# Transformer block: gated, state-space and attention mixing, then sixteen routed experts

A Trainium2 kernel in Tile, and a series of changes to it. Each change is traced through the code, then its result is given.

Three mixing branches are projected and combined, an output projection adds the residual, and a router sends each token to experts of 128-row tiles. Matrix products use float32r pairs: `hi` rounds a piece on `act`, `lo` subtracts on `dve` or `pool`, and `mm3` sums three products in PSUM. In the expert loop `T0[n]` and, if needed, `T1[n]` gather rows by index, run `gate_up`, `hid` and `down`, and add into `out`, while weights of later experts are fetched and split. Large tiles share a few tags: `slot` (16), `far` (`FARS`), `raw` (4) and the `local` tag (16). A tag's tiles get slots in code order, each slot coming free after its tile's last reader.

## The inputs

The reference program's inputs, by name, type and shape:

~~~text
x: float32 [1, 1024, 1024]
norm_mix: float32 [1, 1024]
w_in: float32 [1, 1024, 2304]
sgu_norm: float32 [1, 256]
sgu_w: float32 [1, 4, 128, 128]
sgu_b: float32 [1, 4, 128]
s5_lambda_re: float32 [1, 16, 64]
s5_lambda_im: float32 [1, 16, 64]
s5_log_dt: float32 [1, 16]
s5_b_re: float32 [1, 16, 64, 16]
s5_b_im: float32 [1, 16, 64, 16]
s5_c_re: float32 [1, 16, 16, 64]
s5_c_im: float32 [1, 16, 16, 64]
s5_d: float32 [1, 256]
s5_glu_w: float32 [1, 256, 256]
s5_glu_b: float32 [1, 256]
q_norm: float32 [1, 64]
k_norm: float32 [1, 64]
rel_bias: float32 [1, 8, 513]
out_norm: float32 [1, 1024]
w_out: float32 [1, 1024, 1024]
norm_ffn: float32 [1, 1024]
router_group_w: float32 [1, 1024, 4]
router_group_b: float32 [1, 4]
router_expert_w: float32 [1, 4, 1024, 4]
router_expert_b: float32 [1, 4, 4]
w_gate: float32 [1, 16, 1024, 256]
w_up: float32 [1, 16, 1024, 256]
w_down: float32 [1, 16, 256, 1024]
~~~

## The kernel

This version passes the check below. Parts that the changes do not touch are left out, as marked.

~~~python
import concourse.bass as bass
import concourse.tile as tile
from concourse import mybir
F32 = mybir.dt.float32
F32R = mybir.dt.float32r
BF = mybir.dt.bfloat16
I32 = mybir.dt.int32
AF = mybir.ActivationFunctionType
OP = mybir.AluOpType
AX = mybir.AxisListType
PSUM = bass.MemoryType.PSUM
DRAM = bass.MemoryType.DRAM
S = 1024
D = 1024
KD = 8
NT = 8
NH = 8
NG = 16
NE = 16
EPS = 1e-6
BIG = 1e30
MAGIC_I = 1597463007.0
RND = 12582912.0
SLOTS = 16
FARS = 9
FAR = {"xt", "s5c", "bc_in", "bcm", "s5d", "z5_0", "z5_1", "wsr", "wsh", "vn", "vh", "vl", "oa", "sqa", "w1t", "w1",
       "cs", "cst", "zz", "f5", "w2", "tp5", "yT", "sg5", "sq5", "gluw", "oc", "x2", "h2", "hg", "y", "rwd", "nrel", "zer", "vt"}
def trunk(tc, A, dbg=None, upto="all"):
    nc = tc.nc
    pe, dve, act, pool, sp = nc.tensor, nc.vector, nc.scalar, nc.gpsimd, nc.sync
    stack = []
    def enter(cm):
        stack.append(cm)
        return cm.__enter__()
    consts = enter(tc.tile_pool(name="consts", bufs=1))
    slots = enter(tc.tile_pool(name="slots", bufs=1))
    raws = enter(tc.tile_pool(name="raws", bufs=4))
    small = enter(tc.tile_pool(name="small", bufs=4))
    work = enter(tc.tile_pool(name="work", bufs=2))
    dram = enter(tc.tile_pool(name="dram", bufs=1, space=DRAM))
    region = [None]
    def phase(name):
# ... lines 43 to 45 left out
        region[0] = tc.tile_pool(name=name, bufs=1, reuse_waits="tile")
        pl = enter(region[0])
        def get(nm, shape, dt=F32, tag="a", bufs=16):
            return pl.tile(shape, dt, name=nm, tag=tag, bufs=bufs)
        return get
    local = phase("proj")
    psum_cm = tc.tile_pool(name="psum", bufs=1, space=PSUM)
    psum = enter(psum_cm)
    def const(name, shape, dt=F32):
        return consts.tile(shape, dt, name=name)
    def slot(name, shape, dt=F32, far=None):
        far = name in FAR if far is None else far
        return slots.tile(shape, dt, name=name, tag="far" if far else "slot", bufs=FARS if far else SLOTS)
    def raw(name, shape, dt=F32):
        return raws.tile(shape, dt, name=name, tag="raw")
    def big(name, shape, dt=F32):
        return psum.tile(shape, dt, name=name, tag="big", bufs=3)
    def acc(name, shape, dt=F32):
        return psum.tile(shape, dt, name=name, tag="acc", bufs=2)
    def bc(ap, shape):
        return ap.to_broadcast(shape)
    def dump(name, view):
        if dbg is not None and name in dbg:
            sp.dma_start(dbg[name], view)
    side = []
    def tick(n=1):
        while n and side:
            try:
                next(side[0])
                n -= 1
            except StopIteration:
                side.pop(0)
    def f32(ap):
        return ap.bitcast(F32)
    def rsqrt_steps(out, ss, n, mean):
        p = out.shape[0]
        h = small.tile([128, 16], F32, name="rq_h", tag="rq_h")
        a = small.tile([128, 16], F32, name="rq_a", tag="rq_a")
        y = small.tile([128, 16], F32, name="rq_y", tag="rq_y")
# ... lines 85 to 96 left out
    def rsqrt(*args):
        for _ in rsqrt_steps(*args):
            pass
    def split(hi, lo, src, eng_lo=None):
        act.activation(hi, src, AF.Copy)
        (eng_lo or dve).tensor_tensor(lo, src, f32(hi), op=OP.subtract)
    def mm3(out, ah, al, bh, bl, first, last):
        pe.matmul(out, ah, bh, start=first, stop=False)
        pe.matmul(out, ah, bl, start=False, stop=False)
        pe.matmul(out, al, bh, start=False, stop=last)
    x = A["x"].rearrange("b s d -> (b s) d")
    xt = {}
    def load_x(tb):
        t = slot("xt", [128, D])
        sp.dma_start(t, x[tb * 128:(tb + 1) * 128, :])
        return t
# ... lines 113 to 116 left out
    def junk():
        return work.tile([128, D], BF, name="junk", tag="w2")
    def bcast_row(name, src, n):
        t = slot(name, [128, n])
        act.dma_start(t, bass.AP(tensor=src.tensor, offset=src.offset, ap=[[0, 128], [1, n]]))
        return t
# ... lines 123 to 127 left out
    w_in = A["w_in"]
    def load_w(c0, n, far=()):
        his, los = [], []
        per = 1024 // n
        for r in range(KD // per):
            rw = raw("rw", [128, per, n])
            sp.dma_start(rw, w_in[r * per * 128:(r + 1) * per * 128, c0:c0 + n]
                         .rearrange("(k p) c -> p k c", p=128))
            h = slot("wh", [128, per, n], F32R, far=r in far)
            l = slot("wl", [128, per, n], F32R, far=r in far)
            split(h, l, rw)
            his += [h[:, i] for i in range(per)]
            los += [l[:, i] for i in range(per)]
        return his, los
    def proj(out, sel, w, ks=range(KD)):
        his, los = w
        for k in ks:
            mm3(out, hT[k][:, sel], lT[k][:, sel], his[k], los[k], k == ks[0], k == ks[-1])
    gz = []
    rs = const("rs", [128, NT])
    def sgu_proj(tb):
        a = acc("pj", [128, 512])
        proj(a, slice(tb * 128, (tb + 1) * 128), W["sgu"])
        if tb % 2 == 0:
            gz.append(slot("gz", [128, 2, 512]))
        act.activation(gz[tb // 2][:, tb % 2], a, AF.Gelu_apprx_tanh, scale=rs[:, tb:tb + 1])
    W = {}
    xs = {0: load_x(0), 1: load_x(1)}
    for pr in range(4):
# ... lines 157 to 172 left out
        ss = small.tile([128, 2], F32, name="ssx")
# ... lines 174 to 184 left out
    rsx = work.tile([128, NT, 16], F32, name="rsx", tag="w2")
# ... lines 186 to 201 left out
    def sgu():
        for tq in range(2):
            gq_ = gz[2 * tq:2 * tq + 2]
            sv = small.tile([128, 4], F32, name="sv")
            rv = small.tile([128, 4], F32, name="rv")
# ... lines 207 to 235 left out
            so = small.tile([128, 16], F32, name="so")
            ro = small.tile([128, 16], F32, name="ro")
# ... lines 238 to 291 left out
    SC = 6.283185
    def angles(eng, cs, mul, g0, ng, n, t1, t2):
        sh = [128, ng, n]
        m = bc(mul[:, None, :], sh)
# ... lines 296 to 365 left out
    lagd = dram.tile([NG, 16, 15 * 16], F32, name="lagd")
# ... lines 367 to 386 left out
    def s5():
# ... lines 388 to 401 left out
        def taps(b):
# ... lines 403 to 416 left out
            tp_[b] = work.tile([128, 4, 128], F32, name="tp5", tag="ohs")
# ... lines 418 to 491 left out
        for iq in range(2):
# ... lines 493 to 509 left out
            yield
        if dbg is not None and "o_b" in dbg:
            for h in range(2):
                sp.dma_start(dbg["o_b"].rearrange("(c i) n -> c i n", i=8)[:, :, h * 128:(h + 1) * 128], y5[h])
        for h in range(2):
            sq = slot("sq5", [128, 8, 2, 64])
            yv = y5[h].rearrange("p i (g c) -> p i g c", g=2)
            act.activation(sq, yv, AF.Square)
            s5s = small.tile([128, 8, 2], F32, name="s5s")
            r5s = small.tile([128, 8, 2], F32, name="r5s")
# ... lines 520 to 524 left out
    def qk_proj(name, w):
        out = []
        for tb in range(NT):
            a = acc("pj", [128, 512])
            proj(a, slice(tb * 128, (tb + 1) * 128), w)
            if tb % 2 == 0:
                out.append(slot(name, [128, 2, 512]))
                s16 = small.tile([128, 2, 8], F32, name="s16")
                r16 = small.tile([128, 2, 8], F32, name="r16")
            act.activation(out[-1][:, tb % 2], a, AF.Copy, scale=rs[:, tb:tb + 1])
            sq = work.tile([128, 512], F32, name="sqk", tag="w2")
            act.activation(sq, a, AF.Square, scale=rs[:, tb:tb + 1])
            dve.tensor_reduce(s16[:, tb % 2], sq.rearrange("p (h c) -> p h c", c=64), axis=AX.X, op=OP.add)
            if tb % 2 == 1:
                rsqrt(r16.rearrange("p a b -> p (a b)"), s16.rearrange("p a b -> p (a b)"), 16, 1.0 / 64)
                ov = out[-1].rearrange("p t (h c) -> p t h c", c=64)
                dve.tensor_tensor(ov, ov, bc(r16[:, :, :, None], [128, 2, 8, 64]), op=OP.mult)
            tick(2 if name == "kt" else 1)
        return out
    kt_ = qk_proj("kt", W["k"])
    W["q"] = load_w(768, 512, (0, 1))
    qt_ = qk_proj("qt", W["q"])
    W["v"] = load_w(1792, 512, (3,))
    gqk = const("gqk", [128, 2])
    act.dma_start(gqk, A["qk2"])
    gq = const("gq", [128, 1])
    dve.scalar_tensor_tensor(gq, gqk[:, 0:1], 64 ** -0.5, gqk[:, 1:2], op0=OP.mult, op1=OP.mult)
    kh, kl, q2s, oc = {}, {}, {}, []
    def here(name, shape, i):
        return local(name, shape, F32R, tag="x", bufs=6) if i else raws.tile(shape, F32R, name=name, tag="raw")
    def q_T(i):
        pq = (acc if i > 1 else big)("pq", [128, 4, 128])
        for p_ in range(4):
            pe.transpose(pq[:, p_], qt_[i // 2][:, i % 2, p_ * 128:(p_ + 1) * 128], ident)
        q2 = here("q2", [128, 8, 128], i > 1)
        sides = [(r, slice(64 * r, 64 * r + 64), slice(64 - 64 * r, 128 - 64 * r)) for r in range(2)]
        for r, rows, other in sides:
            act.activation(q2[rows, r:8:2], pq[rows], AF.Copy, scale=gq[rows])
            if r == 0:
                yield
        for r, rows, other in sides:
            dve.scalar_tensor_tensor(q2[other, r:8:2], pq[rows], gq[rows], f32(q2[rows, r:8:2]),
                                     op0=OP.mult, op1=OP.subtract)
        q2s[i] = q2
    def k_T(i):
        pk = (acc if i > 1 else big)("pk", [128, 4, 128])
        for p_ in range(4):
            pe.transpose(pk[:, p_], kt_[i // 2][:, i % 2, p_ * 128:(p_ + 1) * 128], ident)
        kp, ks = i // 2, slice((i % 2) * 128, (i % 2) * 128 + 128)
        if i % 2 == 0:
            for hq in range(2):
                kh[hq, kp] = slot("kh", [128, 4, 256], F32R) if i else here("kh", [128, 4, 256], 0)
            kl[kp] = here("kl", [128, 4, 256], i)
        parts = [(r, hq, slice(64 * r, 64 * r + 64)) for hq in range(2) for r in range(2)]
        his = [kh[hq, kp][rows, r:4:2, ks] for r, hq, rows in parts]
        for (r, hq, rows), hi in zip(parts, his):
            act.activation(hi, pk[rows, 2 * hq:2 * hq + 2], AF.Copy)
        for (r, hq, rows), hi in zip(parts, his):
            dve.tensor_tensor(kl[kp][rows, 2 * hq:2 * hq + 2, ks], pk[rows, 2 * hq:2 * hq + 2], f32(hi), op=OP.subtract)
        for (r, hq, rows), hi in zip(parts, his):
            pool.tensor_copy(kh[hq, kp][64 - 64 * r:128 - 64 * r, r:4:2, ks], f32(hi))
    nb0 = []
    for q in range(2):
        t = work.tile([128, 4, 128], F32, name="nb0", tag="ohs")
        sp.dma_start(t, A["relT"][4 * q:4 * q + 4, :, 512:640].rearrange("h p c -> p h c"))
        pool.memset(t[0:64, :, 64:128], -BIG)
        nb0.append(t)
    vt = []
    nbias = []
    def scores(i, hs):
# ... lines 595 to 598 left out
        ps = big("ps", [128, 1024])
        st = local("st", [128, 640], tag="st", bufs=4) if i else st0[:, hs[0] // 4]
        mn = small.tile([128, 4], F32, name="mn")
        at = [off] if len(hs) == 1 else [512 * (h % 2) + n * (q // 2) for q, h in enumerate(hs)]
        for q, h in enumerate(hs):
            rows = slice(64 * (h % 2), 64 * (h % 2) + 64)
            for kp in range(j0 // 2, i // 2 + 1):
                c0, c1 = max(kp * 256, j0 * 128), min(kp * 256 + 256, (i + 1) * 128)
                o = ps[:, at[q] + c0 - off - base:at[q] + c1 - off - base]
                ks = slice(c0 - kp * 256, c1 - kp * 256)
                pe.matmul(o, q2s[i][:, h], kh[h // 4, kp][:, h % 4, ks], start=True, stop=False)
                pe.matmul(o, q2s[i][rows, h], kl[kp][rows, h // 2, ks], start=False, stop=True)
        for q, h in enumerate(hs):
            bias = nbias[h][:, 640 - n:] if i else nb0[h // 4][:, h % 4]
            dve.tensor_tensor_reduce(out=st[:, q * n:q * n + n], in0=ps[:, at[q]:at[q] + n], in1=bias, scale=-1.0,
                                     scalar=3e38, op0=OP.add, op1=OP.min, accum_out=mn[:, q:q + 1])
        return ps, st, mn
    def soft(i, hs, ps, st, mn):
        n = (min(i, 4) + 1) * 128
        for q, h in enumerate(hs):
            v = st[:, q * n:q * n + n]
            act.activation(v, v, AF.Exp, scale=-1.0, bias=mn[:, q:q + 1], accum_out=ols[i][:, h:h + 1])
    ols, pos = {}, {}
    def swap(i, hs, ps, st, mn):
# ... lines 623 to 626 left out
        if i:
            ph = local("pth", [128, 5, 128], F32R, tag="pth", bufs=2)
            pl = local("ptl", [128, 5, 128], F32R, tag="ptl", bufs=2)
        elif hs[0]:
            pt = slot("pt0", [128, 2, 4, 128], F32R, far=True)
            ph, pl = pt[:, 0], pt[:, 1]
        else:
            ph, pl = (work.tile([128, 4, 128], F32R, name=n_, tag="w2") for n_ in ("pth", "ptl"))
        split(ph[:, :nb], pl[:, :nb], pp[:, :nb])
        return i, hs, ph, pl
    def weighted(i, hs, ph, pl):
# ... lines 638 to 646 left out
        if hs[-1] % 4 == 3:
            oT = work.tile([64, 4, 128], F32, name="ocT", tag="w2")
            act.activation(oT, po, AF.Copy)
            return i, hs[-1] // 4, oT
    def finish(i, hh, oT):
# ... lines 652 to 654 left out
        rl = small.tile([128, 4], F32, name="rl")
# ... lines 656 to 668 left out
    def o_norm(p_):
        s16 = small.tile([128, 2, 8], F32, name="s16")
        r16 = small.tile([128, 2, 8], F32, name="r16")
        for t in range(2):
            sq = work.tile([128, 512], F32, name="sqc", tag="w2")
# ... lines 674 to 678 left out
        for t in range(2):
            ov = oc[p_][:, t].rearrange("p (h c) -> p h c", c=64)
            pool.tensor_tensor(ov, ov, bc(r16[:, t, :, None], [128, 8, 64]), op=OP.mult)
    def o_T(tb, ks, get, psum_):
        if ks.start == 0:
            oT[tb] = [get(n_, [128, 6, 128], F32R) for n_ in ("oTh", "oTl")]
# ... lines 685 to 690 left out
    def w_out_load(k):
        rwo.append(raw("rwo", [128, D]))
        sp.dma_start(rwo[k], A["w_out"][k * 128:(k + 1) * 128, :])
    def w_out_split(k, get, eng=None):
        if k >= len(rwo):
            w_out_load(k)
# ... lines 697 to 702 left out
    def out_steps(h):
# ... lines 704 to 713 left out
        if h == 7:
            gffn = bcast_row("gffn", A["norm_ffn"], D)
            wr = work.tile([128, KD, 20], F32, name="wr", tag="ohs")
# ... lines 717 to 734 left out
    for tb in range(NT):
# ... lines 736 to 738 left out
        if tb in (4, 5):
            n = tb - 4
            if n == 0:
                st0 = slot("st0", [128, 2, 512])
                ols[0] = small.tile([128, 8], F32, name="ol")
# ... lines 744 to 762 left out
    for c0, c1 in ((384, 640), (0, 384)):
        for h, t in enumerate(nbias):
            sp.dma_start(t[:, c0:c1], A["relT"][h, :, c0:c1])
            if c0:
                pool.memset(t[0:64, 576:640], -BIG)
# ... lines 768 to 772 left out
    with tc.manual_schedule(engines=four):
        for n in range(2, last + 3):
# ... lines 775 to 780 left out
            if n < last:
                if h == 0:
                    ols[i] = small.tile([128, 8], F32, name="ol")
# ... lines 784 to 787 left out
            if n != 4:
                fin = weighted(*sw[n - 2 if n < 4 else n - 3])
            if 0 < i < NT - 1 and h in (0, 4):
                prep = (k_T if h else q_T)(i + 1)
            if prep:
# ... lines 793 to 795 left out
            if n == 3:
                v_split(0, slice(1, 2))
            if i in (2, 4, 6) and h == 0:
                oc.append(slot("oc", [128, 2, 512]))
            if (i, h) in ((1, 2), (1, 4), (2, 5), (2, 6)):
                ssm_T(i // 2, int((i, h) in ((1, 4), (2, 6))))
            if i in (2, 4, 6) and h == 4:
                side.append(o_norm(i // 2 - 1))
            tick(2 if i >= NT - 1 else 1)
            if i == 7:
                out_steps(h)
        finish(*fin)
        tick(100)
    if dbg is not None and "o_c" in dbg:
        for q in range(4):
            sp.dma_start(dbg["o_c"].rearrange("(t p) c -> p t c", p=128)[:, 2 * q:2 * q + 2], oc[q])
    local = phase("out")
    out = A["out"]
    h2d = dram.tile([S, D], F32, name="h2d")
    lg = const("lg", [128, NT, 20])
    def room(name, shape, dt=F32):
        return slot(name, shape, dt, far=True)
    wgu, wd = A["w_gu"], A["w_down"]
    class Expert:
        def __init__(self, e):
            self.e = e
            self.g = {}
            self.d = {}
        def fetch_gu(self, i, get, q=sp):
            t = get("rwg", [128, D])
            q.dma_start(t.rearrange("p (k c) -> p k c", k=2),
                        wgu[self.e].rearrange("(p k) c -> p k c", k=8)[:, 2 * i:2 * i + 2, :])
            self.g[i] = [t]
        def fetch_gu4(self, get, q=sp):
            for i in range(4):
                self.fetch_gu(i, get, q)
        def fetch_d2(self, q=sp):
            for r in range(2):
                t = raw("rwd", [128, D])
                q.dma_start(t, wd[self.e, r * 128:(r + 1) * 128, :])
                self.d[r] = [t]
        def hi(self, which, i, get=slot):
            pc = getattr(self, which)[i]
            pc.append(get(which + "h", [128, D], F32R))
            act.activation(pc[1], pc[0], AF.Copy)
        def lo(self, which, i, eng, get=None):
            pc = getattr(self, which)[i]
            t = (get or (local if which == "g" else room))(which + "l", [128, D], F32R)
            eng.tensor_tensor(t, pc[0], f32(pc[1]), op=OP.subtract)
            pc[0] = t
        def gu(self, k, r):
            l, h = self.g[k // 2]
            return [t[:, (k % 2) * 512:(k % 2) * 512 + 512].rearrange("p (m c) -> p m c", m=2)
                    [:, :, r * 128:(r + 1) * 128] for t in (h, l)]
        def dn(self, r, ns):
            l, h = self.d[r]
            return h[:, ns], l[:, ns]
    order = [4 * (i % 4) + i // 4 for i in range(NE)]
    X = [Expert(e) for e in order]
    xrs, x2s, x2p, x2T, r1s, lgp, accs = {}, {}, {}, {}, {}, {}, {}
    def o_load(tb):
        xrs[tb] = slot("xr", [128, D])
        sp.dma_start(xrs[tb], x[tb * 128:(tb + 1) * 128, :])
    def o_mm(tb, nb, ks):
        oh, ol_ = oT[tb]
        tsl = slice(tb * 128, (tb + 1) * 128)
        ns = slice(nb * 512, nb * 512 + 512)
        for k in ks:
# ... lines 864 to 871 left out
            if k == KD - 1:
                if nb == 0:
                    x2s[tb] = slot("x2", [128, D], far=False)
                dve.tensor_tensor(x2s[tb][:, ns], accs[nb], xrs[tb][:, ns], op=OP.add)
    def x2_T(tb, q):
        if q == 0:
            x2p[tb] = big("x2p", [128, KD, 128])
            x2T[tb] = [slot(n_, [128, KD, 128], F32R) for n_ in ("x2Th", "x2Tl")]
            r1s[tb] = small.tile([128, 6], F32, name="r1")
# ... lines 881 to 887 left out
    def x2_norm(tb, between=None):
        e0, s1, h, hk, a, y = (r1s[tb][:, i:i + 1] for i in range(6))
        dve.tensor_scalar(h, s1, e0, 1.0 / D, op0=OP.add, op1=OP.mult)
        dve.tensor_scalar(y.bitcast(I32), h.bitcast(I32), -0.5, MAGIC_I, op0=OP.mult, op1=OP.add)
        dve.tensor_scalar(hk, h, -1.0 / 8192, None, op0=OP.mult)
        for hh, c in ((h, -3.0), (h, -12.0), (hk, 0.09375)):
            if c > 0 and between:
                between()
            dve.scalar_tensor_tensor(a, y, hh, y, op0=OP.mult, op1=OP.mult)
            dve.scalar_tensor_tensor(y, a, c, y, op0=OP.add, op1=OP.mult)
        r1s[tb] = y
    def logits(tb):
        a = lgp[tb] = big("lgp", [128, 512])
        for k, low in [(k, 0) for k in range(KD - 1)] + [(k, 1) for k in range(KD)] + [(KD - 1, 0)]:
            n = 20 if low else 40
            pe.matmul(a[0:n, 0:128], wr2[:, k, 0:n], x2T[tb][low][:, k], start=(k == 0 and not low),
                      stop=(k == KD - 1 and not low))
    def logits_T(tb):
        a = lgp[tb]
        ls = small.tile([40, 128], F32, name="ls", bufs=2)
        dve.tensor_copy(ls, a[0:40, 0:128])
        pe.transpose(a[:, 256:296], ls, ident[0:40, 0:40])
    def logits_add(tb):
        a = lgp[tb]
        dve.scalar_tensor_tensor(lg[:, tb], a[:, 256:276], r1s[tb], br, op0=OP.mult, op1=OP.add)
        dve.scalar_tensor_tensor(lg[:, tb], a[:, 276:296], r1s[tb], lg[:, tb], op0=OP.mult, op1=OP.add)
    def x2_out(tb):
        tsl = slice(tb * 128, (tb + 1) * 128)
        sp.dma_start(out[tsl, :], x2s[tb])
        if dbg is not None and "x2" in dbg:
            sp.dma_start(dbg["x2"][tsl, :], x2s[tb])
    h2s = {}
    def h2_in(tb, q):
        if q == 0:
            h2s[tb] = slot("h2", [128, D])
        cs = slice(q * 512, q * 512 + 512)
        pool.tensor_tensor(h2s[tb][:, cs], x2s[tb][:, cs], gffn[:, cs], op=OP.mult)
    def h2_out(tb):
        h2 = h2s[tb]
        for q in range(2):
            cs = slice(q * 512, q * 512 + 512)
            act.activation(h2[:, cs], h2[:, cs], AF.Copy, scale=r1s[tb])
        sp.dma_start(h2d[tb * 128:(tb + 1) * 128, :], h2)
    def rt(name, shape, dt=F32):
        return consts.tile(shape, dt, name=name)
# ... lines 933 to 958 left out
    EARLY = NT - 2
    exs, rkp = {}, []
    def choose(ts):
        T = ts.stop - ts.start
        if ts.start == 0:
            carve["t"] = slot("rtc", [128, 1024])
        carve["o"] = 0
        v = lg[:, ts].rearrange("p t (a c) -> p t a c", c=4)
        sh = [128, T, 5, 4]
        cm = tmp([128, T * 5, 16]).rearrange("p a (i j) -> p a i j", i=4)
        mx = tmp([128, T, 5])
        ex = tmp(sh)
        vf = v.rearrange("p t a c -> p (t a) c")
        sq = [128, T * 5, 4, 4]
        rank = tmp([128, T * 5, 4])
        dve.tensor_tensor(cm, bc(vf[:, :, None, :], sq), bc(vf[:, :, :, None], sq), op=OP.subtract)
        yield
        dve.tensor_reduce(mx, v, axis=AX.X, op=OP.max)
        dve.tensor_tensor(cm, cm, bc(thr[:, None], sq), op=OP.is_gt)
        yield
        dve.tensor_tensor(ex, v, bc(mx[:, :, :, None], sh), op=OP.subtract)
        dve.tensor_reduce(rank, cm, axis=AX.X, op=OP.add)
        act.activation(ex, ex, AF.Exp)
        yield
        rv = rank.rearrange("p (t a) c -> p t a c", a=5)
        ohg = tmp([128, T, 4])
        dve.tensor_scalar(ohg, rv[:, :, 0], 0.0, None, op0=OP.is_equal)
        s4_ = [128, T, 4, 4]
        dve.scalar_tensor_tensor(sel[:, ts].rearrange("p t (g e) -> p t g e", g=4), rv[:, :, 1:5], 2.0,
                                 bc(ohg[:, :, :, None], s4_), op0=OP.is_lt, op1=OP.mult)
        exs[ts.start] = ex
    def places_in(ts):
        if not rkp:
            rkp.append(big("rkp", [128, 2, 512]))
        T = ts.stop - ts.start
# ... lines 994 to 1008 left out
    def gates(ts):
        T = ts.stop - ts.start
        ex = exs[ts.start]
        g, m = gat[:, ts], meta[:, ts]
        gs = tmp([128, T, 2])
        dve.tensor_reduce(gs[:, :, 0], ex[:, :, 0], axis=AX.X, op=OP.add)
        dve.tensor_tensor(g.rearrange("p t (a c) -> p t a c", c=4), ex[:, :, 1:5],
                          sel[:, ts].rearrange("p t (a c) -> p t a c", c=4), op=OP.mult)
        yield
        dve.tensor_reduce(gs[:, :, 1], g, axis=AX.X, op=OP.add)
        dve.tensor_tensor(gs[:, :, 0], gs[:, :, 0], gs[:, :, 1], op=OP.mult)
        yield
        dve.reciprocal(gs[:, :, 0], gs[:, :, 0])
        dve.tensor_tensor(g, g, bc(gs[:, :, 0:1], [128, T, NE]), op=OP.mult)
        yield
        dve.tensor_copy(m[:, :, :, 2], g)
        dve.tensor_tensor(g, g, m[:, :, :, 2], op=OP.subtract)
        dve.tensor_copy(m[:, :, :, 3], g)
        yield
        dve.tensor_tensor(g, g, m[:, :, :, 3], op=OP.subtract)
        dve.tensor_copy(m[:, :, :, 4], g)
    def bank():
        return ps2.tile([128, 512], F32, name="hp")
    def spots(tiles, cols, tag, b=None):
# ... lines 1033 to 1037 left out
        mt = small.tile([128, 2, 6], F32, name=tag, tag="mt", bufs=8)[:, :n_]
        dve.tensor_copy(mt[:, :, cols], mp)
        return mt
    def index(tiles, mt):
        ix = small.tile([128, 2, 1], I32, name="ix", bufs=8)[:, :len(tiles)]
        dve.tensor_tensor(ix, mt[:, :, 0:1], mt[:, :, 1:2], op=OP.add)
        for i, c in enumerate(tiles):
            c.ix = ix[:, i]
    def weight(tiles, mt):
        dve.tensor_tensor(mt[:, :, 5:6], mt[:, :, 2:3], mt[:, :, 3:4], op=OP.add)
        dve.tensor_tensor(mt[:, :, 5:6], mt[:, :, 5:6], mt[:, :, 4:5], op=OP.add)
        for i, c in enumerate(tiles):
            c.gate = mt[:, i, 5:6]
    def places(tiles, b=None):
        mt = spots(tiles, slice(0, 5), "mt", b)
        index(tiles, mt)
        weight(tiles, mt)
    def pair_find(x_):
        sh = [128, NT, 128]
        x_.oh = work.tile(sh, BF, name="ohp", tag="ohs")
        dve.tensor_tensor(x_.oh, bc(sio[:, None, :], sh), bc(rkm[:, :, x_.e:x_.e + 1], sh), op=OP.is_equal)
    def pair_meta(x_):
        m = rkc[:, :, x_.e]
        x_.pm = small.tile([128, NT, 2, 5], BF, name="pm", bufs=2)
        for c in range(2):
            pool.tensor_tensor(x_.pm[:, :, c], meta[:, :, x_.e, 0:5], bc(m[:, :, c:c + 1], [128, NT, 5]), op=OP.mult)
    def pair_places(x_, b):
        mp = b[:, 256:266].rearrange("p (i m) -> p i m", i=2)
        for t in range(NT):
            pe.matmul(mp, x_.oh[:, t], x_.pm[:, t], start=(t == 0), stop=(t == NT - 1))
        mt = small.tile([128, 2, 6], F32, name="mt", tag="mt", bufs=8)
        dve.tensor_copy(mt[:, :, 0:5], mp)
        return mt
    class Tile:
        def __init__(self, ex, rke=None, banks=("gup1", "hgp0")):
            self.ex, self.rke, self.banks = ex, rke, banks
            self.hg = self.th = self.y = None
            self.py = {}
        def find(self, ts=slice(0, NT)):
            if ts.start == 0:
                self.oh = work.tile([128, NT, 128], BF, name="ohs", tag="ohs")
            sh = [128, ts.stop - ts.start, 128]
            dve.tensor_tensor(self.oh[:, ts], bc(sio[:, None, :], sh), bc(self.rke[:, ts], sh), op=OP.is_equal)
        def gather(self):
            if not self.hg:
                self.room()
            pool.indirect_dma_start(out=self.hg, out_offset=None, in_=h2d[:, :],
                                    in_offset=bass.IndirectOffsetOnAxis(ap=self.ix, axis=0))
        def room(self):
            self.hg = slot("hg", [128, D])
        def rows(self, q):
            if q == 0:
                self.hp = [None, None]
            self.hp[q] = ps2.tile([128, 4, 128], F32, name=f"hgp{q}")
            for k in range(4):
                pe.transpose(self.hp[q][:, k], self.hg[:, 4 * q + k:D:8], ident)
        def rows_hi(self, q):
            if q == 0 and not self.th:
                self.th, self.tl = (slot(n_, [128, KD, 128], F32R) for n_ in ("hgh", "hgl"))
            act.activation(self.th[:, 4 * q:4 * q + 4], self.hp[q], AF.Copy)
        def rows_lo(self, q):
            ks = slice(4 * q, 4 * q + 4)
            dve.tensor_tensor(self.tl[:, ks], self.hp[q], f32(self.th[:, ks]), op=OP.subtract)
        def rows_split(self, q):
            self.rows_hi(q)
            self.rows_lo(q)
        def gate_up(self, r, k0=0, k1=KD):
            if k0 == 0:
                self.a = ps2.tile([128, 4, 128], F32, name=self.banks[r])[:, 0:2]
                if r == 0:
                    self.a0 = self.a
            for k in range(k0, k1):
                mm3(self.a, self.th[:, k], self.tl[:, k], *self.ex.gu(k, r), k == 0, k == KD - 1)
        def silu(self, r):
            a = self.a if r else self.a0
            if r == 0:
                self.sg, self.hh = {}, {}
            self.sg[r] = work.tile([128, 2, 128], F32, name="sg", tag="w2")
            act.activation(self.sg[r][:, 0], a[:, 0], AF.Silu)
        def gated(self, r):
            a = self.a if r else self.a0
            dve.scalar_tensor_tensor(self.sg[r][:, 1], a[:, 1], self.gate, self.sg[r][:, 0], op0=OP.mult, op1=OP.mult)
        def hid(self, r):
            if r == 0:
                self.hb = bank()
                self.p2 = self.hb[:, 0:256].rearrange("p (r c) -> p r c", r=2)
            pe.transpose(self.p2[:, r], self.sg[r][:, 1], ident)
        def hid_hi(self, r):
            self.hh[r] = work.tile([128, 2, 128], F32R, name="hh", tag="hh", bufs=4)
            act.activation(self.hh[r][:, 0], self.p2[:, r], AF.Copy)
        def hid_lo(self, r):
            dve.tensor_tensor(self.hh[r][:, 1], self.p2[:, r], f32(self.hh[r][:, 0]), op=OP.subtract)
        def hid_split(self, r):
            self.hid_hi(r)
            self.hid_lo(r)
        def down(self, r, nb):
            ns = (slice(0, 512), slice(512, 768), slice(768, 1024))[nb]
            if r == 0:
                self.py[nb] = ps2.tile([128, ns.stop - ns.start], F32, name=f"yp{nb}"), ns
            mm3(self.py[nb][0], self.hh[r][:, 0], self.hh[r][:, 1], *self.ex.dn(r, ns), r == 0, r == 1)
        def copy(self, nb):
            if nb == 0 and not self.y:
                self.y = slot("y", [128, D], far=self is not T0[0])
            p, ns = self.py[nb]
            if nb == 1:
# ... lines 1143 to 1145 left out
        def put(self):
            pool.indirect_dma_start(out=out[:, :], out_offset=bass.IndirectOffsetOnAxis(ap=self.ix, axis=0),
                                    in_=self.y, in_offset=None, compute_op=OP.add)
        def whole(self):
            self.th, self.tl = (slot(n_, [128, KD, 128], F32R) for n_ in ("hgh", "hgl")) if not self.th else (self.th, self.tl)
            ps = [(b_, bank() if b_ is None else ps2.tile([128, 512], F32, name=b_)) for b_ in (None, "hgp0", "hgp1")]
# ... lines 1152 to 1175 left out
    def ranks(e):
        return rk[:, :, e:e + 1]
    T0 = [Tile(x_, ranks(x_.e), ("gup0", "gup1")) for x_ in X]
    T1 = [Tile(x_) for x_ in X]
    early, late = slice(0, EARLY), slice(EARLY, NT)
    o_load(0)
    with tc.manual_schedule(engines=four | {mybir.EngineType.SP}):
        for tb in range(NT):
# ... lines 1184 to 1186 left out
            if tb == 0:
                for k in range(KD):
                    if k > 1:
                        w_out_split(k, local)
                    if k == KD - 1:
                        o_T(1, slice(0, 6), local, big)
                    for nb in range(2):
                        o_mm(0, nb, (k,))
# ... lines 1195 to 1198 left out
            o_mm(tb, 0, range(4))
            tick(2)
            if tb == 1:
                x2_T(0, 0)
# ... lines 1203 to 1207 left out
            if tb == 1:
                for i in range(4):
                    X[0].fetch_gu(i, raw)
            if tb == NT - 1:
                for i in (2, 3):
                    X[0].hi("g", i)
                    X[0].lo("g", i, dve if i == 3 else pool)
                X[0].fetch_d2()
                X[1].fetch_gu(0, slot)
                X[1].fetch_gu(1, room)
                X[1].fetch_gu(2, room)
            o_mm(tb, 0, range(4, KD))
            tick(2)
            logits(po)
            h2_out(po)
            o_mm(tb, 1, range(4))
            logits_T(po)
            logits_add(po)
            if 0 < tb < NT - 1:
                o_T(tb + 1, slice(0, 6), local, big)
            if tb == NT - 2:
                for i in (0, 1):
                    X[0].hi("g", i, room)
                    X[0].lo("g", i, dve if i else pool, room)
                side.extend((choose(early), gates(early)))
            if tb == NT - 1:
                tick(100)
                places_in(early)
                T0[0].find(early)
            x2_T(tb, 0)
            h2_in(tb, 0)
            tick(2)
            o_mm(tb, 1, range(4, KD))
            tick(2)
        x2_T(tb, 1)
        h2_in(tb, 1)
        X[1].fetch_gu(3, local)
        X[2].fetch_gu(0, local)
        X[2].fetch_gu(1, local)
        x2_out(tb)
        X[1].fetch_d2()
        logits(tb)
        x2_norm(tb, lambda: logits_T(tb))
        h2_out(tb)
        X[2].fetch_gu(2, local)
        X[2].fetch_gu(3, local)
        logits_add(tb)
        side.append(choose(late))
        tick(100)
        places_in(late)
        T0[0].find(late)
    psum_cm.__exit__(None, None, None)
    stack.remove(psum_cm)
    ps2 = enter(tc.tile_pool(name="ps2", bufs=1, space=PSUM))
    def count(n, **k):
        return nc.values_load(cnt[0:1, order[n]:order[n] + 1], min_val=0, max_val=S, **k)
    def second(n):
        with tc.If(count(n, engines=(mybir.EngineType.Pool,)) > 128):
            T1[n].gather()
    def warm(n, b):
        jp, z = ps2.tile([128, 512 if b == "yp0" else 256], F32, name=b), small.tile([128, 1], F32, name="z", bufs=2)
# ... lines 1269 to 1272 left out
    with tc.manual_schedule(engines=four):
        X[0].hi("d", 0)
        X[0].hi("d", 1)
        z0 = warm(6, "yp0")
        mt = spots([T0[0]], slice(0, 2), "mt")
        index([T0[0]], mt)
        T0[0].gather()
        X[3].fetch_gu(0, local, pool)
        z1 = warm(40, "yp2")
        side.append(gates(late))
        tick(100)
        dve.tensor_scalar(rka, rk, 1.0 / 128, -63.5 / 128, op0=OP.mult, op1=OP.add)
        dve.tensor_scalar(rka, rka, RND, RND, op0=OP.add, op1=OP.subtract)
        dve.scalar_tensor_tensor(rkm, rka, -128.0, rk, op0=OP.mult, op1=OP.add)
        sh = [128, NT, NE, 2]
        dve.tensor_tensor(rkc, bc(rka[:, :, :, None], sh), bc(sio[:, None, None, 0:2], sh), op=OP.is_equal)
        X[0].lo("d", 0, pool, local)
        pair_meta(X[1])
        pair_find(X[1])
        mt = pair_places(X[1], bank())
        index((T0[1], T1[1]), mt)
        T0[1].gather()
        weight((T0[1], T1[1]), mt)
        mt = spots([T0[0]], slice(2, 5), "mg")
        cnp = ps2.tile([128, NE], F32, name="yp1")
        for t in range(NT):
            pe.matmul(cnp, ones, sel[:, t], start=(t == 0), stop=(t == NT - 1))
        for q in range(2):
            T0[0].rows(q)
        weight([T0[0]], mt)
        for q in range(2):
            T0[0].rows_split(q)
        dve.tensor_scalar(cnt[:, 0:NE], cnp, z0, z1, op0=OP.max, op1=OP.max)
        dve.tensor_reduce(cnt[:, NE:NE + 1], cnp, axis=AX.X, op=OP.max)
        T1[0].rke = small.tile([128, NT, 1], F32, name="re_", bufs=2)
        dve.tensor_scalar(T1[0].rke, ranks(order[0]), -128.0, None, op0=OP.add)
        T1[0].find()
        X[3].fetch_gu(1, local, act)
        for n, e in enumerate(order):
            t, x_ = T0[n], X[n]
            x1, t1 = (X[n + 1], T0[n + 1]) if n + 1 < NE else (None, None)
            x2_, t2 = (X[n + 2], T0[n + 2]) if n + 2 < NE else (None, None)
            def ahead(i):
                if n + 3 < NE and (n or i > 1):
                    X[n + 3].fetch_gu(i, local)
            if n:
                x_.hi("d", 1)
                x_.lo("d", 0, dve, room)
            x_.lo("d", 1, dve, room if n else local)
            if x2_:
                x2_.fetch_d2()
            if x1:
                x1.hi("g", 0)
                if t2:
                    pair_meta(x2_)
                    pair_find(x2_)
                x1.lo("g", 0, pool)
                ahead(0)
                x1.hi("g", 1)
                x1.lo("g", 1, pool)
                ahead(1)
            t.gate_up(0)
            t.silu(0)
            t.gated(0)
            if x1:
                x1.hi("g", 2)
                x1.lo("g", 2, dve)
                ahead(2)
                x1.hi("g", 3)
            t.gate_up(1, 0, 6)
            t.hid(0)
            t.gate_up(1, 6)
            v = count(n)
            if not x1:
                most = nc.values_load(cnt[0:1, NE:NE + 1], min_val=0, max_val=S)
            t.hid_split(0)
            t.silu(1)
            t.gated(1)
            if t1:
                t1.rows(0)
                t1.rows(1)
                t1.rows_hi(0)
                t1.rows_hi(1)
            if t2:
                mt = pair_places(x2_, t.hb)
            if x1:
                x1.lo("g", 3, dve)
                ahead(3)
            t.down(0, 0)
            t.hid(1)
            t.hid_split(1)
            if t1:
                t1.rows_lo(0)
            if x1:
                x1.hi("d", 0)
            if t2:
                index((t2, T1[n + 2]), mt)
                weight((t2, T1[n + 2]), mt)
                t2.gather()
            if n == 0:
                places([T1[0]], t.hb)
                second(0)
            if t1:
# ... lines 1376 to 1385 left out
        with tc.If(most > 256):
            for n, e in enumerate(order):
                v = count(n)
                with tc.If(v > 256):
                    x_ = Expert(e)
                    x_.fetch_gu4(local)
                    x_.fetch_d2()
                    for i in range(4):
                        x_.hi("g", i)
                        x_.lo("g", i, dve)
                    for r in range(2):
                        x_.hi("d", r)
                        x_.lo("d", r, dve)
                    r_ = small.tile([128, NT, 1], F32, name="re_", bufs=2)
                    dve.tensor_scalar(r_, ranks(e), -128.0, None, op0=OP.add)
                    with tc.For_i(256, v, 128):
                        dve.tensor_scalar(r_, r_, -128.0, None, op0=OP.add)
                        more = Tile(x_, r_)
                        more.find()
                        places([more])
# ... lines 1406 to 1408 left out
def layout(inputs):
    import numpy as np
    i = {k: np.asarray(v) for k, v in inputs.items()}
    f = np.ascontiguousarray
    o = {"x": i["x"], "w_in": i["w_in"][0]}
    lr, li = i["s5_lambda_re"][0].T, i["s5_lambda_im"][0].T
    o["lam2"] = np.stack([np.concatenate([lr, lr]), np.concatenate([li, li])], 1)
    br, bi = (i[n][0].transpose(1, 0, 2) for n in ("s5_b_re", "s5_b_im"))
    cr, ci = (i[n][0].transpose(2, 0, 1) for n in ("s5_c_re", "s5_c_im"))
    o["bc2"] = np.stack([np.concatenate(p) for p in ((br, bi), (bi, br), (cr, ci), (ci, cr))], 1)
    o["log_dt"] = i["s5_log_dt"][0]
    o["s5_dT"] = i["s5_d"][0].reshape(16, 16).T
    o["glu_w"] = i["s5_glu_w"][0]
    o["glu_b"] = i["s5_glu_b"][0]
    o["sgu_norm"] = i["sgu_norm"][0]
    o["sgu_bT"] = i["sgu_b"][0].T
    o["sgu_wT"] = i["sgu_w"][0].transpose(2, 0, 1)
    o["qk2"] = np.stack([np.concatenate([i[n][0]] * 2) for n in ("q_norm", "k_norm")], 1)
    o["norm_ffn"] = i["norm_ffn"][0]
    o["gT"] = np.stack([i[n][0].reshape(8, 128).T for n in ("norm_mix", "out_norm", "norm_ffn")], 1)
    o["w_out"] = i["w_out"][0]
    o["w_router"] = np.concatenate([i["router_group_w"][0], i["router_expert_w"][0].transpose(1, 0, 2).reshape(D, 16)], 1)
    o["b_router"] = np.concatenate([i["router_group_b"][0], i["router_expert_b"][0].reshape(16)])
    o["w_gu"] = np.concatenate([i["w_gate"][0], i["w_up"][0]], 2)
    o["w_down"] = i["w_down"][0]
    rb = i["rel_bias"][0]
    rx = np.concatenate([np.repeat(rb[:, 512:], 639 - 255, axis=1), rb[:, 129:512][:, ::-1]], axis=1)
    o["relT"] = np.stack([rx[:, 127 - q:767 - q] for q in range(128)], 1)
    return {k: f(v) for k, v in o.items()}
def kernel(**inputs):
    import concourse.bacc as bacc
    from concourse.bass_utils import run_bass_kernel_spmd
    nc = bacc.Bacc("TRN2", target_bir_lowering=False, num_devices=1)
    arrays, A = {}, {}
    for name, a in layout(inputs).items():
        arrays[f"in_{name}"] = a
        A[name] = nc.dram_tensor(f"in_{name}", a.shape, mybir.dt.from_np(a.dtype), kind="ExternalInput").ap()
    A["out"] = nc.dram_tensor("out_0", (S, D), F32, kind="ExternalOutput").ap()
    with tile.TileContext(nc) as tc:
        for cm in reversed(trunk(tc, A)):
            cm.__exit__(None, None, None)
    r = run_bass_kernel_spmd(nc, [arrays], core_ids=[0])
    return r.results[0]["out_0"].reshape(1, S, D)
~~~

## The check

Each version is built for the chip and then run in the instruction-level simulator with its race detector on. The run must end, and the outputs must be finite and agree with the reference within bounds. A version can fail by a data race (a PSUM bank conflict among them), a semaphore race, a deadlock, NaN or inf, wrong values, a read of memory that it has not written, or a refusal by the build. The simulator fills memory that was never written with NaN and refuses most reads of bytes that still belong to an earlier tile. Tile gives a tile its slot at its first write; tiles of one tag take their slots in the order in which the code first writes them, while other ready work may be reordered; a deadlock over slots is found when the kernel is built.

## Change 1, to the kernel above

~~~diff
--- before.py
+++ after.py
@@ -22,7 +22,7 @@
 MAGIC_I = 1597463007.0
 RND = 12582912.0
 SLOTS = 16
-FARS = 9
+FARS = 12
 FAR = {"xt", "s5c", "bc_in", "bcm", "s5d", "z5_0", "z5_1", "wsr", "wsh", "vn", "vh", "vl", "oa", "sqa", "w1t", "w1",
        "cs", "cst", "zz", "f5", "w2", "tp5", "yT", "sg5", "sq5", "gluw", "oc", "x2", "h2", "hg", "y", "rwd", "nrel", "zer", "vt"}
 def trunk(tc, A, dbg=None, upto="all"):
@@ -1103,9 +1103,10 @@
             self.rows_lo(q)
         def gate_up(self, r, k0=0, k1=KD):
             if k0 == 0:
-                self.a = ps2.tile([128, 4, 128], F32, name=self.banks[r])[:, 0:2]
+                b = ps2.tile([128, 4, 128], F32, name=self.banks[r])
+                self.a = b[:, 0:2]
                 if r == 0:
-                    self.a0 = self.a
+                    self.a0, self.b0 = self.a, b.rearrange("p a b -> p (a b)")
             for k in range(k0, k1):
                 mm3(self.a, self.th[:, k], self.tl[:, k], *self.ex.gu(k, r), k == 0, k == KD - 1)
         def silu(self, r):
@@ -1336,7 +1337,7 @@
             t.gated(0)
             if x1:
                 x1.hi("g", 2)
-                x1.lo("g", 2, dve)
+                x1.lo("g", 2, dve, room)
                 ahead(2)
                 x1.hi("g", 3)
             t.gate_up(1, 0, 6)
@@ -1354,9 +1355,9 @@
                 t1.rows_hi(0)
                 t1.rows_hi(1)
             if t2:
-                mt = pair_places(x2_, t.hb)
+                mt = pair_places(x2_, t.b0)
             if x1:
-                x1.lo("g", 3, dve)
+                x1.lo("g", 3, dve, room)
                 ahead(3)
             t.down(0, 0)
             t.hid(1)
@@ -1438,7 +1439,7 @@
 def kernel(**inputs):
     import concourse.bacc as bacc
     from concourse.bass_utils import run_bass_kernel_spmd
-    nc = bacc.Bacc("TRN2", target_bir_lowering=False, num_devices=1)
+    nc = bacc.Bacc("TRN2", target_bir_lowering=False, num_devices=1, dynamic_dma_scratch_size=4096)
     arrays, A = {}, {}
     for name, a in layout(inputs).items():
         arrays[f"in_{name}"] = a
~~~

The change enlarges the far pool to 12 slots, puts the low halves of gate/up pieces 2 and 3 there, moves `pair_places` into the `gup0` bank and sets the DMA scratch to 4096. Two things are to be checked: whether the `far` slots free in the order their tiles are first written, and whether `a0` is fully read before `pair_places` starts matmuls in `b0`.

At `n == 0` the `far` tag holds both halves of `X[0].g[0]` and `g[1]` (four) for `T0[0]` and `T1[0]`, `X[1].g[1]` and `g[2]` as fetched, and `T0[1].hg`. `x1.lo("g", 1, pool)` is the last read of the fetched `g[1]`, so `x1.lo("g", 2, dve, room)` makes seven again, and it is the last read of the fetched `g[2]`; `t1.rows` then frees `T0[1].hg`. Four halves, two `gl`, the `hg` of `T0[2]`, `T1[0]` and `T1[1]` and one `y` make ten. A later trip has four `gl`, two `dl`, three `hg` and two `y`: eleven. Twelve slots leave no holder waiting for a later tile. The three added slots cost 12,288 bytes a partition, which the scratch gives up in falling from 16 KiB to 4,096.

`a0` is columns 0-255 of `gup0`; `pair_places` writes columns 256-265. Its `start=(t == 0)` clears written-bits over the bank but no data (the Trainium skill, PSUM), and `a0`'s sum ended at `k == KD - 1`. `t.silu(0)` and `t.gated(0)` read it earlier in the code and share its bank, so the matmuls wait for both.

Verdict: it passes the check.

Result: the version passed the check.

## Change 2, on top of change 1

~~~diff
--- before.py
+++ after.py
@@ -1337,7 +1337,7 @@
             t.gated(0)
             if x1:
                 x1.hi("g", 2)
-                x1.lo("g", 2, dve, room)
+                x1.lo("g", 2, dve)
                 ahead(2)
                 x1.hi("g", 3)
             t.gate_up(1, 0, 6)
@@ -1357,7 +1357,7 @@
             if t2:
                 mt = pair_places(x2_, t.b0)
             if x1:
-                x1.lo("g", 3, dve, room)
+                x1.lo("g", 3, dve)
                 ahead(3)
             t.down(0, 0)
             t.hid(1)
~~~

The change writes the low halves of gate/up pieces 2 and 3 to `local` tiles again, leaving the 12 far slots and the smaller DMA scratch in place. Two things are to be checked: whether the 16 `local` slots serve these tiles and the `ahead` fetches in first-write order without a circular wait, and whether the remaining `far` tiles still find released slots in theirs.

With `get` omitted, `lo` takes `local` for `"g"`. When `x1.lo("g", 2, dve)` comes at `n == 0`, `local` holds four low halves of `X[0]` (`g[2]`, `g[3]`, both `d`), `X[1].g[3]` as fetched, four pieces of `X[2]`, two of `X[3]` and two low halves of `X[1]`: 13. This one is the 14th, `ahead(2)` the 15th, `x1.lo("g", 3, dve)` the 16th. That subtraction is the last read of the fetched `X[1].g[3]`, so `ahead(3)` takes its slot.

A later trip starts with 12: four low halves of `X[n]`, four pieces each of `X[n+1]` and `X[n+2]`. Each piece adds a low half, frees its fetch and adds one `ahead`, so the peak is 16. The other slots reused are those of `X[n-1]`, whose tiles take nothing from `local`; no circle forms.

In `far`, the four `X[0]` halves stand with two fetched pieces and two `hg`, later with three `hg` and one `y`: eight. From `n == 1` two `dl`, three `hg` and two `y` make seven. Twelve slots cover both.

Verdict: it passes the check.

Result: the version passed the check.

## Change 3, on top of change 2

~~~diff
--- before.py
+++ after.py
@@ -22,7 +22,7 @@
 MAGIC_I = 1597463007.0
 RND = 12582912.0
 SLOTS = 16
-FARS = 12
+FARS = 9
 FAR = {"xt", "s5c", "bc_in", "bcm", "s5d", "z5_0", "z5_1", "wsr", "wsh", "vn", "vh", "vl", "oa", "sqa", "w1t", "w1",
        "cs", "cst", "zz", "f5", "w2", "tp5", "yT", "sg5", "sq5", "gluw", "oc", "x2", "h2", "hg", "y", "rwd", "nrel", "zer", "vt"}
 def trunk(tc, A, dbg=None, upto="all"):
@@ -831,16 +831,16 @@
                 self.fetch_gu(i, get, q)
         def fetch_d2(self, q=sp):
             for r in range(2):
-                t = raw("rwd", [128, D])
+                t = (room if r else raw)("rwd", [128, D])
                 q.dma_start(t, wd[self.e, r * 128:(r + 1) * 128, :])
                 self.d[r] = [t]
         def hi(self, which, i, get=slot):
             pc = getattr(self, which)[i]
             pc.append(get(which + "h", [128, D], F32R))
             act.activation(pc[1], pc[0], AF.Copy)
-        def lo(self, which, i, eng, get=None):
+        def lo(self, which, i, eng):
             pc = getattr(self, which)[i]
-            t = (get or (local if which == "g" else room))(which + "l", [128, D], F32R)
+            t = pc[0].bitcast(F32R)
             eng.tensor_tensor(t, pc[0], f32(pc[1]), op=OP.subtract)
             pc[0] = t
         def gu(self, k, r):
@@ -1229,7 +1229,7 @@
             if tb == NT - 2:
                 for i in (0, 1):
                     X[0].hi("g", i, room)
-                    X[0].lo("g", i, dve if i else pool, room)
+                    X[0].lo("g", i, dve if i else pool)
                 side.extend((choose(early), gates(early)))
             if tb == NT - 1:
                 tick(100)
@@ -1287,7 +1287,7 @@
         dve.scalar_tensor_tensor(rkm, rka, -128.0, rk, op0=OP.mult, op1=OP.add)
         sh = [128, NT, NE, 2]
         dve.tensor_tensor(rkc, bc(rka[:, :, :, None], sh), bc(sio[:, None, None, 0:2], sh), op=OP.is_equal)
-        X[0].lo("d", 0, pool, local)
+        X[0].lo("d", 0, pool)
         pair_meta(X[1])
         pair_find(X[1])
         mt = pair_places(X[1], bank())
@@ -1318,8 +1318,8 @@
                     X[n + 3].fetch_gu(i, local)
             if n:
                 x_.hi("d", 1)
-                x_.lo("d", 0, dve, room)
-            x_.lo("d", 1, dve, room if n else local)
+                x_.lo("d", 0, dve)
+            x_.lo("d", 1, dve)
             if x2_:
                 x2_.fetch_d2()
             if x1:
@@ -1439,7 +1439,7 @@
 def kernel(**inputs):
     import concourse.bacc as bacc
     from concourse.bass_utils import run_bass_kernel_spmd
-    nc = bacc.Bacc("TRN2", target_bir_lowering=False, num_devices=1, dynamic_dma_scratch_size=4096)
+    nc = bacc.Bacc("TRN2", target_bir_lowering=False, num_devices=1)
     arrays, A = {}, {}
     for name, a in layout(inputs).items():
         arrays[f"in_{name}"] = a
~~~

The change computes low halves in place, fetches the second down-weight piece into `room`, and restores nine far slots and the default DMA scratch. Two things are to be checked: whether the `raw` tile of `X[0].fetch_d2()` gets a slot before `X[0].hi("d", 0)` needs it while `X[0].g` keeps its low halves in `raw`, and whether nine `far` slots hold every tile live together.

`X[0].fetch_gu(i, raw)` at `tb == 1` puts four pieces into the four `raw` slots. `lo` now writes `pc[0].bitcast(F32R)`, so `X[0].g[i][0]` remains that `raw` tile, and `ex.gu` hands it to `mm3`. All four are held until `gate_up` of `T0[0]`, and `T1[0]` after it, have read them. `X[0].fetch_d2()` at `tb == NT - 1` wants a fifth `raw` tile for `r == 0`.

`X[0].hi("d", 0)` reads that tile and opens the expert section on `act`. It writes `dh` with tag `slot`; `T0[0].rows_split(q)` comes later on `act` and writes `hgh` with the same tag, so `hgh` cannot precede `dh`. The circle: `rwd` needs a slot of `X[0].g`; those need `t.gate_up(0)`; that needs `T0[0].th`; that stands behind `X[0].hi("d", 0)`; that needs `rwd`. No `raw` slot ever comes free.

The nine `far` slots are tight too: two `gh`, two fetched pieces of `X[1]`, three `rwd`, and the `hg` of `T0[2]` and `T1[0]` fill them, so the `hg` of `T1[1]` finds none free. The `raw` circle closes first, before the expert loop.

Verdict: it deadlocks.

Result: the version deadlocked.

~~~text
DeadlockException: Deadlock detected!
Tile rwd_5734 (needed by I-5735, InstDMACopy from kernel.py::835) is waiting for a slot of tag 'raw' of pool 'raws' (bufs=4); all of that tag's slots are held by rwg_4932, rwg_4934, rwg_4936, rwg_4938.
If the tiles on a line above must be live at the same time, raise bufs= for their tag or give some of them another tag.
  line 1448, in kernel: with tile.TileContext(nc) as tc:
~~~

## Change 4, on top of change 2

~~~diff
--- before.py
+++ after.py
@@ -829,18 +829,18 @@
         def fetch_gu4(self, get, q=sp):
             for i in range(4):
                 self.fetch_gu(i, get, q)
-        def fetch_d2(self, q=sp):
-            for r in range(2):
-                t = raw("rwd", [128, D])
-                q.dma_start(t, wd[self.e, r * 128:(r + 1) * 128, :])
+        def fetch_d2(self, gets=None):
+            for r, get in enumerate(gets or (raw, room)):
+                t = get("rwd", [128, D])
+                sp.dma_start(t, wd[self.e, r * 128:(r + 1) * 128, :])
                 self.d[r] = [t]
         def hi(self, which, i, get=slot):
             pc = getattr(self, which)[i]
             pc.append(get(which + "h", [128, D], F32R))
             act.activation(pc[1], pc[0], AF.Copy)
-        def lo(self, which, i, eng, get=None):
+        def lo(self, which, i, eng):
             pc = getattr(self, which)[i]
-            t = (get or (local if which == "g" else room))(which + "l", [128, D], F32R)
+            t = pc[0].bitcast(F32R)
             eng.tensor_tensor(t, pc[0], f32(pc[1]), op=OP.subtract)
             pc[0] = t
         def gu(self, k, r):
@@ -1213,7 +1213,7 @@
                 for i in (2, 3):
                     X[0].hi("g", i)
                     X[0].lo("g", i, dve if i == 3 else pool)
-                X[0].fetch_d2()
+                X[0].fetch_d2((room, room))
                 X[1].fetch_gu(0, slot)
                 X[1].fetch_gu(1, room)
                 X[1].fetch_gu(2, room)
@@ -1229,7 +1229,7 @@
             if tb == NT - 2:
                 for i in (0, 1):
                     X[0].hi("g", i, room)
-                    X[0].lo("g", i, dve if i else pool, room)
+                    X[0].lo("g", i, dve if i else pool)
                 side.extend((choose(early), gates(early)))
             if tb == NT - 1:
                 tick(100)
@@ -1246,7 +1246,6 @@
         X[2].fetch_gu(0, local)
         X[2].fetch_gu(1, local)
         x2_out(tb)
-        X[1].fetch_d2()
         logits(tb)
         x2_norm(tb, lambda: logits_T(tb))
         h2_out(tb)
@@ -1287,7 +1286,7 @@
         dve.scalar_tensor_tensor(rkm, rka, -128.0, rk, op0=OP.mult, op1=OP.add)
         sh = [128, NT, NE, 2]
         dve.tensor_tensor(rkc, bc(rka[:, :, :, None], sh), bc(sio[:, None, None, 0:2], sh), op=OP.is_equal)
-        X[0].lo("d", 0, pool, local)
+        X[0].lo("d", 0, pool)
         pair_meta(X[1])
         pair_find(X[1])
         mt = pair_places(X[1], bank())
@@ -1314,13 +1313,13 @@
             x1, t1 = (X[n + 1], T0[n + 1]) if n + 1 < NE else (None, None)
             x2_, t2 = (X[n + 2], T0[n + 2]) if n + 2 < NE else (None, None)
             def ahead(i):
-                if n + 3 < NE and (n or i > 1):
-                    X[n + 3].fetch_gu(i, local)
+                if n == 0 and i > 1:
+                    X[3].fetch_gu(i, local)
             if n:
                 x_.hi("d", 1)
-                x_.lo("d", 0, dve, room)
-            x_.lo("d", 1, dve, room if n else local)
-            if x2_:
+                x_.lo("d", 0, dve)
+            x_.lo("d", 1, dve)
+            if n and x2_:
                 x2_.fetch_d2()
             if x1:
                 x1.hi("g", 0)
@@ -1343,6 +1342,11 @@
             t.gate_up(1, 0, 6)
             t.hid(0)
             t.gate_up(1, 6)
+            if n == 0:
+                X[1].fetch_d2((raw, raw))
+                X[2].fetch_d2()
+            if n + 4 < NE:
+                X[n + 4].fetch_gu4(local)
             v = count(n)
             if not x1:
                 most = nc.values_load(cnt[0:1, NE:NE + 1], min_val=0, max_val=S)
~~~

The change computes low halves in place, fetches experts four ahead, and moves the down-weight fetches of `X[1]` and `X[2]` behind the first expert's `gate_up`. Two things are to be checked: whether every reader of `X[0].g`, `T1[0]` included, can finish before `x1.hi("d", 0)` needs the `raw` tiles reusing those slots, and whether `fetch_gu4(local)` finds released `local` slots in first-write order.

The four `raw` slots hold `X[0].g[0]` to `g[3]`, and the in-place `lo` leaves their low halves there. `X[1].fetch_d2((raw, raw))` stands after `t.gate_up(1, 6)`, so the reads by `T0[0]` come before it. `T1[0]` is also a `Tile` of `X[0]` and needs the same pieces. Its index comes from `places([T1[0]], t.hb)` and its rows from `second(0)`, both written after `x1.hi("d", 0)`.

`x1.hi("d", 0)` first writes a `dh` with tag `slot`; `act` must round the gathered rows of `T1[0]` into `hgh`, a later tile of that tag, before any product with `X[0].g`. The circle: the first `rwd` of `X[1]` waits for one of four `raw` slots; none is released before `T1[0]` has read; its `hgh` waits behind the `dh` of `x1.hi("d", 0)`; that reads the `rwd`.

`fetch_gu4(local)` is not the cause. At `n == 0` `local` holds one piece of `X[1]`, four of `X[2]` and three of `X[3]`; four more make 12 and `ahead(3)` 13. The next trip's fourth piece is the 17th and waits for `X[1].g[3]`, whose readers stand behind the stuck `act`.

Verdict: it deadlocks.

Result: the version deadlocked.

~~~text
DeadlockException: Deadlock detected!
Tile rwd_6162 (needed by I-6163, InstDMACopy from kernel.py::835) is waiting for a slot of tag 'raw' of pool 'raws' (bufs=4); all of that tag's slots are held by rwg_4932, rwg_4934, rwg_4936, rwg_4938.
Tile rwg_6511 (needed by I-6512, InstDMACopy from kernel.py::826) is waiting for a slot of tag 'a' of pool 'out' (bufs=16); all of that tag's slots are held by rwg_5849, rwg_5851, rwg_5853, rwg_5888, rwg_5890, rwg_5957, rwg_6086, rwg_6131, rwg_6170, rwg_6172, rwg_6174, rwg_6176, rwg_6223, rwg_6505, rwg_6507, rwg_6509.
If the tiles on a line above must be live at the same time, raise bufs= for their tag or give some of them another tag.
  line 1452, in kernel: with tile.TileContext(nc) as tc:
~~~
